# A change to a kernel

A Trainium2 kernel in raw Bass. Each change is traced through the code before it is run; then its result is given, and at the end why.

## The inputs

From the reference program:

~~~python
D_MODEL = 1024
BATCH = 1
SEQ = 512
DEPTH = 1
DEC_BATCH = 8
DEC_SEQ = 8
PAST_LEN = 2048
PAGE_SIZE = 128
H_A = 8
DH_A = D_MODEL // 16
A_W = H_A * DH_A
MOBA_BLOCK = 256
MOBA_TOPK = 3
MOBA_Q_CHUNK = 64
ROT_DIMS = DH_A // 4
ROPE_THETA = 500000.0
H_M = 4
DH_M = D_MODEL // 8
M_W = H_M * DH_M
MLSTM_CHUNK = 128
FORGET_BIAS_LO = 3.0
FORGET_BIAS_HI = 6.0
D_FF = 4 * D_MODEL
RMS_EPS = 1e-6
SPLIT_SIZES = (A_W, A_W, A_W, M_W, M_W, M_W, M_W, H_M, H_M, D_MODEL, D_MODEL)
D_IN = sum(SPLIT_SIZES)
kernel_name = 'moba_mlstm_gated_hybrid_step'
_drawn_inputs = setup_inputs
def setup_inputs(seed: int = 0) -> dict:
    key = jax.random.key(seed)
    ks = jax.random.split(key, 24)
    n_pages = PAST_LEN // PAGE_SIZE
    n_pool = (DEC_BATCH * n_pages * 5) // 4
    nrm = jax.random.normal
    f32 = jnp.float32
    x_prompt = nrm(ks[0], (BATCH, SEQ, D_MODEL), f32)
    x_sample = nrm(ks[1], (DEC_BATCH, DEC_SEQ, D_MODEL), f32)
    cache_k = nrm(ks[2], (n_pool, PAGE_SIZE, H_A, DH_A), f32)
    cache_v = nrm(ks[3], (n_pool, PAGE_SIZE, H_A, DH_A), f32)
    state_C = 0.3 * nrm(ks[4], (DEC_BATCH, H_M, DH_M, DH_M), f32)
    state_n = 0.3 * nrm(ks[5], (DEC_BATCH, H_M, DH_M), f32)
    state_m = nrm(ks[6], (DEC_BATCH, H_M), f32)
    page_table = jax.random.permutation(ks[7], n_pool)[:DEC_BATCH * n_pages].reshape(DEC_BATCH, n_pages).astype(jnp.int32)
    g_pre_mix = 1.0 + 0.05 * nrm(ks[8], (D_MODEL,), f32)
    w_in = nrm(ks[9], (D_MODEL, D_IN), f32) * D_MODEL ** -0.5
    b_if = jnp.concatenate([0.1 * nrm(ks[10], (H_M,), f32),
                            jnp.linspace(FORGET_BIAS_LO, FORGET_BIAS_HI, H_M, dtype=f32) + 0.1 * nrm(ks[11], (H_M,), f32)])
    w_attn_br = nrm(ks[12], (A_W, D_MODEL), f32) * A_W ** -0.5
    w_mlstm_br = nrm(ks[13], (M_W, D_MODEL), f32) * M_W ** -0.5
    w_out = nrm(ks[14], (D_MODEL, D_MODEL), f32) * D_MODEL ** -0.5
    g_post_mix = 1.0 + 0.05 * nrm(ks[15], (D_MODEL,), f32)
    g_pre_mlp = 1.0 + 0.05 * nrm(ks[16], (D_MODEL,), f32)
    w_up = nrm(ks[17], (D_MODEL, D_FF), f32) * D_MODEL ** -0.5
    w_down = nrm(ks[18], (D_FF, D_MODEL), f32) * D_FF ** -0.5
    g_post_mlp = 1.0 + 0.05 * nrm(ks[19], (D_MODEL,), f32)
    return {'x_prompt': x_prompt, 'x_sample': x_sample, 'cache_k': cache_k, 'cache_v': cache_v,
            'state_C': state_C, 'state_n': state_n, 'state_m': state_m, 'page_table': page_table,
            'g_pre_mix': g_pre_mix, 'w_in': w_in, 'b_if': b_if, 'w_attn_br': w_attn_br,
            'w_mlstm_br': w_mlstm_br, 'w_out': w_out, 'g_post_mix': g_post_mix, 'g_pre_mlp': g_pre_mlp,
            'w_up': w_up, 'w_down': w_down, 'g_post_mlp': g_post_mlp}
def setup_inputs(seed=0):
    import zlib
    import numpy as np
    out = dict(_drawn_inputs(seed))
    spreads = {}
    factors = {}
    for name, (base, spread) in spreads.items():
        noise = np.random.default_rng([zlib.crc32(name.encode()), seed]).standard_normal(out[name].shape)
        drawn = base * np.exp(spread * noise) if base else spread * noise
        out[name] = __import__('jax').numpy.asarray(drawn.astype(out[name].dtype))
    for name, factor in factors.items():
        out[name] = (out[name] * factor).astype(out[name].dtype)
    return out
~~~

## The kernel

This version passes the check below. Parts that the changes do not touch are left out, as marked.

~~~python
from contextlib import ExitStack, contextmanager
import concourse.bass as bass
from concourse import mybir
ALU = mybir.AluOpType
ACT = mybir.ActivationFunctionType
F32 = mybir.dt.float32
F32R = mybir.dt.float32r
I32 = mybir.dt.int32
X = mybir.AxisListType.X
NEG = -1.0e30
P = 128
D = 1024
KT = D // P
T = 512
PT = T // P
B, S = 8, 8
NS = B * S
# ... lines 18 to 21 left out
HP = HA // 2
HM, DM = 4, 128
PAGE, NPAGE = 128, 16
BLOCKS, TOPK = 8, 3
# ... lines 26 to 29 left out
CH = 512
# ... lines 31 to 37 left out
class Count:
# ... lines 39 to 41 left out
    def value(self, scale=1, plus=0):
        v = (self.base + self.n) * scale + plus
        return v if self.i is None or not self.per else self.i * (self.per * scale) + v
    def add(self, k=1):
# ... lines 46 to 49 left out
        self.eng, self.of = eng, {}
# ... lines 51 to 65 left out
        self.eng, self.sem, self.count = eng, sem, count
# ... lines 67 to 75 left out
):
# ... lines 77 to 79 left out
    R3 = R2 + 71680
# ... lines 81 to 85 left out
    def sb(name, shape, dt=F32, region=None, offset=None):
        size = 4
        for s in shape[1:]:
            size *= s
        where = at[region] if offset is None else offset
        if offset is None:
            at[region] = (where + size + 31) // 32 * 32
            assert at[region] <= tops[region], (name, at[region], tops[region])
        return nc.alloc_sbuf_tensor_at(name, shape, dt, offset=where)
# ... lines 95 to 119 left out
    fin = sb("fin", [P, TILES, D], F32, offset=R2 + 8 * HALFT * 4)
    wide = sb("wide", [P, TILES, D], F32, offset=at["R2"])
    xn = sb("xn", [P, TILES, D], F32, offset=at["R2"])
    assert at["R2"] + TILES * D * 4 <= R3
    g2B = sb("g2B", [P, D], F32, offset=R2)
    sg = sb("sg", [P, 2 * KT * NT], F32, "R3")
    at["R3"] = R3
    hid = stacked("hid", "R3", False)
    xn0 = sb("xn0", [P, TILES, D], F32, offset=R2 + 36864)
    junk = sb("junk", [P, D], F32, offset=R3)
    junk2 = sb("junk2", [P, D], F32, offset=R2 + 4096)
    at["R3"] = R3
    wo_res = pair("wo_res", [P, KT, CH], "R3")
    x = sb("x", [P, TILES, D], F32, "R4")
    at["R4"] = R4
    mlT = pair("mlT", [P, HM, NT], "R4")
    rt = [sb(f"rt{j}", [P, PT, HA, HALF], F32, "R4") for j in range(2)]
    at["R2"] = R2
# ... lines 138 to 143 left out
    nM = sb("nM", [HM, NT], F32, offset=R3)
    sC = sb("sC", [P, B * HM, DM], F32, offset=R3 + 4096)
    sCT = sb("sCT", [P, B * HM, DM], F32, offset=R3 + 20480)
    mnum = [sb(f"mnum{j}", [P, HM, DM + 1], F32, offset=R3 + 20480 + j * 2080) for j in range(2)]
    CTn = [sb(f"CTn{j}", [P, HM, DM + 1], F32, offset=R3 + 20480 + 4160 + j * 2080) for j in range(2)]
    Cst = sb("Cst", [P, HM, DM], F32, offset=R3 + 20480 + 8320)
    nst = sb("nst", [HM, DM], F32, offset=R3 + 20480 + 8320 + 2048)
# ... lines 151 to 165 left out
    kT = sb("kT", [P, HP, CH], F32, "R2")
# ... lines 167 to 174 left out
    gB = sb("gB", [P, D], F32, "RC")
    sPT = [sb("sPT0", [P, 4, P], F32, offset=at["RC"])]
    snn = sb("snn", [B, HM * DM], F32, "RC")
# ... lines 178 to 196 left out
    rinv = sb("rinv", [P, TILES], F32, "RC")
# ... lines 198 to 207 left out
    mlast = sb("mlast", [HM, PT + B], F32, "RC")
# ... lines 209 to 224 left out
    sneg = sb("sneg", [P, BLOCKS], F32, "RC")
    smx = sb("smx", [P, 1], F32, "RC")
    snx = sb("snx", [P, 1], F32, "RC")
    sbias = sb("sbias", [P, BLOCKS], F32, "RC")
    sown = sb("sown", [P, S], F32, "RC")
    snext = sb("snext", [P, S], F32, "RC")
# ... lines 231 to 236 left out
    ps = nc.alloc_psum_tensor("ps", [P, 8, CH], F32)
    def sem(name):
        if name not in names:
            names[name] = stack.enter_context(nc.semaphore(name))
        return names[name]
# ... lines 242 to 252 left out
    def w_load(eng, n, src, k=1):
# ... lines 254 to 256 left out
        eng.wait_ge(sem(f"w_split{j}"), u.value())
# ... lines 258 to 275 left out
    def w_high(eng, n, width=CH):
# ... lines 277 to 279 left out
        eng.wait_ge(sem(f"w_in{j}"), u.value(16, 16))
        eng.wait_ge(sem(f"w_used{j}"), u.value())
# ... lines 282 to 285 left out
    def w_low(eng, n, width=CH):
# ... lines 287 to 289 left out
        eng.wait_ge(sem(f"w_high{j}"), u.value(1, 1))
# ... lines 291 to 294 left out
    def take_step(eng, n):
# ... lines 296 to 298 left out
        eng.wait_ge(sem(f"w_split{j}"), u.value(1, 1))
# ... lines 300 to 304 left out
    def banks(*turns):
        free = {f"free{b}": sum(b < t for t in turns) for b in range(max(turns))}
        return free | {f"full{b}": sum(b < t - 1 for t in turns) for b in range(max(turns) - 1)}
    def fill(eng, n, b):
        eng.wait_ge(sem(f"free{b}"), n[f"free{b}"].value())
# ... lines 310 to 313 left out
    def drain(eng, n, b, last=False, kept=0):
        if last:
            eng.wait_ge(sem(f"w_used{NSLOT - 1}"), n[f"slot{NSLOT - 1}"].value(1, -(kept // NSLOT)))
        else:
            eng.wait_ge(sem(f"full{b}"), n[f"full{b}"].value(1, 1))
            n[f"full{b}"].add()
    def drained(ins, n, b):
        ins.then_inc(sem(f"free{b}"), 1)
# ... lines 322 to 326 left out
    def w_high_kept(eng, n, dst, k):
# ... lines 328 to 330 left out
        eng.wait_ge(sem(f"w_in{j}"), u.value(16, 16))
        eng.activation(dst[0][:, k, :], w32[:, j, :], ACT.Copy).then_inc(sem(f"w_high{j}"), 1)
        u.add()
        c.n += 1
    def w_low_kept(eng, n, dst, k):
# ... lines 336 to 338 left out
        eng.wait_ge(sem(f"w_high{j}"), u.value(1, 1))
# ... lines 340 to 367 left out
    def tokens_chunk(eng, n, left, kt, ready=None, side=None):
# ... lines 369 to 391 left out
    def features_chunk(eng, n, right, kt, nts=4, early=()):
# ... lines 393 to 396 left out
        for k, half in parts:
# ... lines 398 to 417 left out
    def first_act(eng, n):
        eng.wait_ge(sem("filled"), FILLS)
        eng.activation(sqe[:, 0:1], eps[:, :], ACT.Sqrt).then_inc(sem("root"), 1)
        for t in range(TILES + 2):
            if t < TILES:
                r = rows(t)
                eng.wait_ge(sem(f"x_in{t}"), 16)
                eng.activation(junk[0:r, :], x[0:r, t, :], ACT.Square, accum_out=ssq[0:r, t:t + 1])\
                   .then_inc(sem("squares"), 1)
                eng.wait_ge(sem("squares"), t + 1)
# ... lines 428 to 448 left out
    def norm_tile(eng, tag, e, t, src, dst, gain):
        r = rows(t)
        eng.wait_ge(sem("rms"), tag * TILES + e + 1)
        eng.reciprocal(rinv[0:r, t:t + 1], rms[0:r, t:t + 1]).then_inc(sem("rinv"), 1)
        eng.wait_ge(sem("rinv"), tag * TILES + e + 1)
        eng.scalar_tensor_tensor(out=dst[0:r, t, :], in0=src[0:r, t, :], scalar=rinv[0:r, t:t + 1],
                                 in1=gain[0:r, :], op0=ALU.mult, op1=ALU.mult).then_inc(sem("normed"), 1)
    def keep_busy(eng, b, times):
        for _ in range(times):
            eng.transpose(ps[:, b, 0:P], ident[:, :], ident[:, :])
# ... lines 459 to 476 left out
    def first_half_in(eng):
        for t in range(3):
            for j in range(2):
                eng.wait_ge(sem(f"free{first_bank(t, j)}"), 1)
    def second_half_in(eng):
        eng.wait_ge(sem("free7"), 1)
        for b in (1, 3, 5):
            eng.wait_ge(sem(f"free{b}"), 2)
# ... lines 485 to 488 left out
    def first_high(eng, n, t):
        for j in range(2):
            b = first_bank(t, j)
            drain(eng, n, b)
            eng.activation(turned(t, j, hT[0]), in_bank(t, b), ACT.Copy).then_inc(sem("turned_high"), 1)
# ... lines 494 to 504 left out
    def all_out(eng, n):
        for b in range(8):
            eng.wait_ge(sem(f"free{b}"), n[f"free{b}"].value())
# ... lines 508 to 529 left out
        order = Order(eng, sem("masked"), n_masks)
# ... lines 531 to 547 left out
    def load_x(eng, tag, after=None):
# ... lines 549 to 553 left out
    def load_g(eng, g, name="g_in"):
        eng.dma_start(gB[:, :], g.rearrange("(a n) -> a n", a=1).broadcast_to([P, D])).then_inc(sem(name), 16)
# ... lines 556 to 585 left out
    def pe_project(eng, n):
        first_half_in(eng)
        features_chunk(eng, n, hT, KT, early={0: lambda: first_turn(eng, n, PT), EARLY - 1: lambda: second_half_in(eng)})
        pe_gates_in(eng, n)
        for b in (5, 6, 7):
            eng.wait_ge(sem(f"free{b}"), n[f"free{b}"].value())
# ... lines 592 to 598 left out
    def copy_tokens(eng, n, dst, mine):
        low = n["low_part"]
        for t in range(TILES):
            if t == PT and mine == 0:
                drain(eng, n, t, True)
                eng.activation(dst(t), ps[LOW, t, :], ACT.Copy).then_inc(sem("low_part"), 1)
# ... lines 605 to 607 left out
            if t == PT:
                eng.wait_ge(sem("low_part"), low.value(1, 1))
# ... lines 610 to 650 left out
    def dve_tokens(eng, n, first):
# ... lines 652 to 664 left out
        eng.wait_ge(sem("low_part"), low.value(1, 1))
# ... lines 666 to 677 left out
    def chunk_out(eng, first, tiles=range(TILES)):
        for t in tiles:
            eng.wait_ge(sem(f"free{t}"), FREE0[t] + 1 + (t >= 3) + TOKEN_CHUNKS.index(first) + 1)
    FREE0 = [1, 2, 1, 2, 1, 2, 0, 1]
    def act_project(eng, n):
        for _ in range(KT):
            w_high(eng, n)
        for b in range(8):
            if b % 2 == 0:
                drain(eng, n, b)
                drained(eng.activation(qmT[:, b // 2, 0:HALFT], ps[:, b, 0:HALFT], ACT.Copy), n, b)
# ... lines 689 to 693 left out
        for h in range(2):
            drain(eng, n, 3 + h, h == 1)
            c = slice(h * HALFT, (h + 1) * HALFT)
            eng.activation(rf[:, c], ps[32:32 + HM, 3 + h, 0:HALFT], ACT.Copy).then_inc(sem("r_in"), 1)
# ... lines 698 to 731 left out
        order = Order(eng, sem("rotated"), Count())
        for which, first in enumerate((QA, KA)):
# ... lines 734 to 801 left out
    GROUPS = NPAGE // 4
    ALL_GROUPS = B * GROUPS
# ... lines 804 to 916 left out
        for which in range(2):
# ... lines 918 to 942 left out
    def act_prompt(eng, n):
# ... lines 944 to 950 left out
        def turned(u):
            w = (SLOTS[u][1] + 1) * P
            eng.wait_ge(sem("a_pv"), u)
            for h2 in range(2):
                eng.wait_ge(sem("a_prT_ps"), 2 * u + h2 + 1)
                eng.activation(prT[:, h2, 0:w], ps[:, 4 + h2, 0:w], ACT.Copy).then_inc(sem("a_prT"), 1)
        def queries(i):
            eng.wait_ge(sem("a_turned"), 2 * i + 1)
            eng.wait_ge(sem("a_scores"), 8 * (i - 1) if i >= 2 else 0)
            eng.activation(QT[:, i % 2, :], ps[:, 7, :], ACT.Copy).then_inc(sem("a_qT"), 1)
        def out(i):
            eng.wait_ge(sem("a_pv"), 4 * i + 4)
            eng.activation(attT[0][:, i, 0:T], ps[:, 6, :], ACT.Copy).then_inc(sem("a_high"), 1)
        queries(0)
        eng.wait_ge(sem("d_out"), 48)
# ... lines 966 to 978 left out
    def dve_prompt(eng, n):
        order = Order(eng, sem("a_steps"), Count())
        def maxima(u):
            qt = SLOTS[u][1]
            for h2 in range(2):
# ... lines 984 to 987 left out
                eng.tensor_scalar(anx[:, h2:h2 + 1], amx[:, h2:h2 + 1], -SC, None, ALU.mult).then_inc(sem("a_max"), 1)
# ... lines 989 to 1004 left out
        for dst, which in ((QTs, 0), (KTs, 1)):
# ... lines 1006 to 1038 left out
    def m_emptied(eng, use):
        eng.wait_ge(sem(f"m_free{m_bank(use)}"), M_USES.index(use) // 3 + 1)
# ... lines 1041 to 1046 left out
    def pe_mlstm(eng):
# ... lines 1048 to 1110 left out
        eng.wait_ge(sem("d_C_in"), 16)
        for g in range(B):
            state_turn(g)
            if g == B - 1:
                eng.wait_ge(sem("d_n_in"), 16)
# ... lines 1116 to 1170 left out
        for g in range(B):
            m_emptied(eng, f"CT{g}")
        m_emptied(eng, "se0")
        for half in "ab":
# ... lines 1175 to 1184 left out
        m_emptied(eng, "sqk")
        eng.wait_ge(sem("s_qn"), 1)
        eng.matmul(ps[:, b, 0:HM * NS], ones[0:NS, :], sA[0:NS, :, :].rearrange("p h n -> p (h n)"),
                   start=True, stop=False)
# ... lines 1189 to 1194 stand in the diff
                       start=(h == 0), stop=False)
        picked = ident[:, :].rearrange("p (j n) -> p j n", n=32)[:, :, 0:S]
        for half in "ab":
            m_emptied(eng, f"sqC{half}")
            for q in range(4):
                h = 2 * (half == "b") + q // 2
# ... lines 1201 to 1206 stand in the diff
        yield
        numerator(0)
# ... lines 1209 to 1217 left out
        b = m_take(eng, "sn")
        mm = eng.matmul(ps[0:B, b, :], same[:, :, 0], km[0:NS, PT].rearrange("p h d -> p (h d)"),
                        start=True, stop=True)
        m_full(mm, "sn")
# ... lines 1222 to 1272 left out
    def act_mlstm(eng):
# ... lines 1274 to 1289 left out
        def out_high(c):
            b = m_read(eng, f"hT{c}")
            eng.activation(mlT[0][:, :, c * P:(c + 1) * P], heads_of(b, P), ACT.Copy).then_inc(sem("m_high"), 1)
# ... lines 1293 to 1311 left out
        m_emptied(eng, "sgap")
# ... lines 1313 to 1317 left out
        m_freed(eng.activation(se1[:, :, :], heads_of(b, NS), ACT.Copy), "se1")
# ... lines 1319 to 1328 left out
        m_freed(eng.activation(sqC[:, 0], ps[:, b, :], ACT.Copy), "sqCa")
        yield
        b = m_read(eng, "sden")
# ... lines 1332 to 1337 stand in the diff
        yield
        yield
        eng.wait_ge(sem("free4"), FREE0[PT] + 1 + 1 + 3)
# ... lines 1341 to 1343 left out
        yield
        m_emptied(eng, "soT")
# ... lines 1346 to 1359 stand in the diff
        out_high(0)
        yield
# ... lines 1362 to 1386 left out
        eng.dma_start(m_prompt.rearrange("a h -> h a"), mlast[:, PT - 1:PT]).then_inc(sem("m_out"), 16)
        yield
    def dve_mlstm(eng):
        order = Order(eng, sem("m_steps"), Count())
# ... lines 1391 to 1464 left out
        eng.scalar_tensor_tensor(out=r1[:, :], in0=rf[:, :], scalar=-1.0, in1=rf[:, :], op0=ALU.mult, op1=ALU.min)\
# ... lines 1466 to 1468 left out
        order(eng.scalar_tensor_tensor(out=rf[:, :], in0=rf[:, :], scalar=0.0, in1=r1[:, :],
                                       op0=ALU.min, op1=ALU.subtract))
# ... lines 1471 to 1517 left out
        m_freed(eng.tensor_tensor(sq[:, :, :, 0:S], heads_of(b, NS).rearrange("p h (g s) -> p h g s", s=S),
                                  qmT[:, :, T:NT].rearrange("p h (g s) -> p h g s", s=S), ALU.mult), "se0")
# ... lines 1520 to 1522 left out
        m_freed(eng.tensor_tensor(sA[0:NS, :, :], heads_of(b, NS, NS), sA[0:NS, :, :], ALU.mult), "sqk")
# ... lines 1524 to 1534 left out
        yield
        m_emptied(eng, "sden")
        m_emptied(eng, "se1")
# ... lines 1538 to 1543 stand in the diff
        state(0)
        yield
        yield
# ... lines 1547 to 1554 left out
        b = m_read(eng, "sn")
        for h in range(HM):
            ins = eng.scalar_tensor_tensor(out=snn[:, h * DM:(h + 1) * DM], in0=snn[:, h * DM:(h + 1) * DM],
                                           scalar=sdecT[:, h:h + 1], in1=ps[0:B, b, h * DM:(h + 1) * DM],
                                           op0=ALU.mult, op1=ALU.add)
        m_freed(ins, "sn")
        divide(0)
        yield
        m_emptied(eng, "snum")
        b = m_read(eng, "soT")
        m_freed(eng.tensor_tensor(sml[:, :, :], heads_of(b, NS), sden[:, :, :], ALU.mult), "soT")
# ... lines 1566 to 1605 left out
        m_freed(eng.tensor_copy(nst[:, :], ps[0:HM, b, 0:P]), "Cb")
        yield
    def pool_mlstm(eng):
# ... lines 1609 to 1614 stand in the diff
                          sq[:, :, :, 0:S],
                          snT[:, :, :].unsqueeze(3).broadcast_to([P, HM, B, S]), ALU.mult).then_inc(sem("s_qn"), 1)
        m_emptied(eng, "gt")
        m_emptied(eng, "gts")
        m_emptied(eng, "skT")
        eng.tensor_tensor(km[0:NS, PT], km[0:NS, PT], wide_of(gt[0:NS, PT, 3, :], DM), ALU.mult)\
           .then_inc(sem("s_k"), 1)
        eng.wait_ge(sem("s_k"), 1)
        def keys_by_batch(h):
            eng.tensor_tensor(skw[h % 2][:, :, :], km[0:NS, PT, h, :].unsqueeze(1).broadcast_to([NS, B // 2, DM]),
                              same4[:, :].unsqueeze(2).broadcast_to([NS, B // 2, DM]), ALU.mult)\
               .then_inc(sem("s_kw"), 1)
        def weigh(c):
            m_emptied(eng, f"kT{c}")
            eng.tensor_tensor(km[:, c], km[:, c], wide_of(gt[:, c, 3, :], DM), ALU.mult).then_inc(sem("m_kw"), 1)
        keys_by_batch(0)
        keys_by_batch(1)
        for g in range(B):
            m_emptied(eng, f"CT{g}")
            own = sC[:, g * HM:(g + 1) * HM, :]
            eng.tensor_tensor(own, own, wide_of(e3b[:, PT + g, :], DM), ALU.mult).then_inc(sem("s_decayed"), 1)
        weigh(0)
        for h in range(2, HM):
# ... lines 1638 to 1645 stand in the diff
            page = eng.value_load(pt_sb[0:1, bass.ds(b * NPAGE + g * 4 + j, 1)],
                                  min_val=0, max_val=pool.shape[0] - 1)
            eng.dma_start(ring[:, 4 * (g % 2) + j, :], flat[bass.ds(page, 1), :, :].rearrange("a p n -> (a p) n"))\
               .then_inc(sem(f"{arrived}{g % 2}"), 16)
    def sp_decode(eng, n):
        for s in range(DSLOTS):
            if s + 2 < ALL_GROUPS:
                eng.wait_ge(sem("k_free"), s + 1)
                pages(eng, cache_k, kring, "k_in", (s + 2) // GROUPS, (s + 2) % GROUPS)
# ... lines 1655 to 1657 left out
        for half in range(2):
            eng.memset(spow[:, half * (NS // 2):(half + 1) * (NS // 2)], 0.0).then_inc(sem("v_free"), 1)
    def pool_values(eng):
# ... lines 1661 to 1665 left out
        with eng.Fori(0, B) as b:
            for g in range(GROUPS):
                eng.wait_ge(sem("v_free"), b * GROUPS + g + 1)
                pages(eng, cache_v, vring, "v_in", b, g)
    def pe_decode(eng, n, main):
# ... lines 1671 to 1684 stand in the diff
                                start=True, stop=True)
            mm.then_inc(sem("p_S_ps"), 1)
# ... lines 1687 to 1699 left out
        def own_turn(b):
            eng.wait_ge(sem("p_own"), b + 1)
            eng.wait_ge(sem("p_sown"), min(b + 2, B))
            eng.transpose(ps[0:NS, 7, 2 * P:3 * P], spow[:, :], ident[:, :]).then_inc(sem("p_ownT_ps"), 1)
        def values(m):
            b, g = m // GROUPS, m % GROUPS
# ... lines 1706 to 1728 left out
        for s in range(DSLOTS):
# ... lines 1730 to 1734 left out
            if VALS <= s < ALL_GROUPS + VALS:
                probs_turn(s - VALS)
            if s % GROUPS == 0 and s < ALL_GROUPS:
                own(s // GROUPS)
            if s % GROUPS == 2 and VALS <= s:
                if (s - VALS) // GROUPS < B:
                    own_turn((s - VALS) // GROUPS)
            if s % GROUPS == 3 and s >= GROUPS + VALS + 1:
                out_turn((s - GROUPS - VALS - 1) // GROUPS)
            for _ in range(pieces_in(s)):
                next(main)
            if s < ALL_GROUPS:
                keys_turn(s, 2)
                keys_turn(s, 3)
            if VALS <= s < ALL_GROUPS + VALS:
# ... lines 1750 to 1752 left out
    def out_cols(dst, b, g):
        return dst[g, :, T + b * S:T + (b + 1) * S]
# ... lines 1755 to 1760 stand in the diff
                eng.wait_ge(sem("p_kT_ps"), 3 * m + 1)
# ... lines 1762 to 1768 stand in the diff
            g = m % GROUPS
            eng.activation(sS[:, g * CH:(g + 1) * CH], ps[:, 4, :], ACT.Copy).then_inc(sem("p_S"), 1)
        def exps(m):
            b, g = m // GROUPS, m % GROUPS
            if g == 0:
                eng.wait_ge(sem("p_bias"), b + 1)
                eng.wait_ge(sem("p_total"), b)
            eng.wait_ge(sem("p_PT_ps"), max(m - 1, 0))
            for k in range(2):
                c = slice(k * 2 * PAGE, (k + 1) * 2 * PAGE)
                eng.activation(sP[m % 2][:, c], sS[:, g * CH:(g + 1) * CH][:, c], ACT.Exp,
                               bias=sbias[:, 2 * g + k:2 * g + k + 1], scale=SC,
                               accum_out=srs[:, 2 * g + k:2 * g + k + 1]).then_inc(sem("p_exp"), 1)
            if g == 0:
                eng.activation(spow[:, b * S:(b + 1) * S], sown[:, :], ACT.Exp, bias=snx[:, :], scale=SC,
                               accum_out=srs[:, BLOCKS:BLOCKS + 1]).then_inc(sem("p_own"), 1)
        def probs(m):
            eng.wait_ge(sem("p_PT_ps"), m + 1)
            eng.wait_ge(sem("v_free"), m + 1)
            eng.activation(sPT[m % 2][:, :, :], ps[:, 5, :].rearrange("p (j n) -> p j n", n=P), ACT.Copy)\
               .then_inc(sem("p_PT"), 1)
        def out(o):
            eng.wait_ge(sem("p_OT_ps"), o + 1)
            for k in range(2):
                g = slice(k * DH, (k + 1) * DH)
                eng.activation(out_cols(attT[0], o, g), turned_out(k), ACT.Copy).then_inc(sem("p_high"), 1)
        eng.wait_ge(sem("v_free"), 2)
        for s in range(DSLOTS):
            if EXPS <= s < ALL_GROUPS + EXPS:
                exps(s - EXPS)
            act_gates(eng, n, A_SLOTS + s - 1)
            if 1 <= s <= ALL_GROUPS:
                scores(s - 1)
            if s < ALL_GROUPS:
                keys(s, 0)
            if VALS <= s < ALL_GROUPS + VALS:
                probs(s - VALS)
            if s % GROUPS == 3 and s >= GROUPS + VALS + 1:
# ... lines 1807 to 1812 stand in the diff
        order = Order(eng, sem("p_steps"), Count())
        def queries(k):
            eng.wait_ge(sem("p_S_ps"), max(GROUPS * (k - 1), 0))
# ... lines 1816 to 1820 left out
        def keys(m, h):
            if h == 1:
                eng.wait_ge(sem("p_kT_ps"), 3 * m + 2)
# ... lines 1824 to 1830 stand in the diff
            eng.wait_ge(sem("p_sown"), k + 1)
            order(eng.tensor_reduce(smax[:, BLOCKS:BLOCKS + 1], snext[:, :], X, ALU.max))
        def reduce(m):
            g = m % GROUPS
            s = sS[:, g * CH:(g + 1) * CH].rearrange("p (n k) -> p n k", k=2 * PAGE)
            eng.wait_ge(sem("p_S"), m + 1)
# ... lines 1837 to 1845 stand in the diff
            order(eng.tensor_tensor(seq[:, :, :], of_m, of_n, ALU.is_equal))
            order(eng.tensor_tensor(seq[:, :, :], seq[:, :, :], earlier[:, :, :], ALU.mult))
            order(eng.tensor_tensor(scmp[:, :, :], of_m, of_n, ALU.is_gt))
            order(eng.tensor_tensor(scmp[:, :, :], scmp[:, :, :], seq[:, :, :], ALU.add))
            order(eng.tensor_reduce(srank[:, :], scmp[:, :, :], X, ALU.add))
            order(eng.tensor_scalar(sneg[:, :], srank[:, :], TOPK - 0.5, NEG, ALU.is_gt, ALU.mult))
# ... lines 1852 to 1859 stand in the diff
        def total(b):
            eng.wait_ge(sem("p_exp"), BLOCKS * b + BLOCKS)
            eng.wait_ge(sem("p_own"), b + 1)
            order(eng.tensor_reduce(srt[:, :], srs[:, :], X, ALU.add))
            eng.reciprocal(sri[:, :], srt[:, :]).then_inc(sem("p_total"), 1)
        def divide(b):
# ... lines 1866 to 1868 left out
            eng.tensor_scalar(sO[:, :], ps[:, 6, 0:P], sri[:, :], None, ALU.mult).then_inc(sem("p_O"), 1)
# ... lines 1870 to 1880 left out
        for s in range(DSLOTS):
            if s % GROUPS == 2 and s >= GROUPS + VALS:
                divide((s - GROUPS - VALS) // GROUPS)
            dve_branches(eng, n, A_SLOTS + s - 1)
            if s < ALL_GROUPS:
                keys(s, 1)
            if 1 <= s <= ALL_GROUPS:
# ... lines 1888 to 1904 stand in the diff
                w_low(eng, n)
    def branch_out(eng, n, i):
# ... lines 1907 to 1911 left out
        drained(eng.scalar_tensor_tensor(out=sg_at(KT + f, h), in0=sg_at(KT + f, h), scalar=1.0, in1=ps[:, h, 0:HALFT],
                                         op0=ALU.add, op1=ALU.mult), n, h)
# ... lines 1914 to 1930 left out
        for half, _ in enumerate(kept_tiles(eng, n, uT, wo_res)):
# ... lines 1932 to 1947 left out
    def act_merge(eng, n):
        for f in range(KT):
            w_high(eng, n)
            for h in range(2):
                skip(n, h, h == 1)
                eng.wait_ge(sem("u_sum"), 2 * f + h + 1)
                eng.activation(uT[0][:, f, h * HALFT:(h + 1) * HALFT], u_at(f, h), ACT.Copy, scale=0.5)\
# ... lines 1955 to 1959 left out
        def squares(t, c, e):
            drain(eng, n, t, t == PT and c == 0, KT)
            if t < PT:
                eng.wait_ge(sem("mix_sq"), c * PT + e)
                eng.activation(junk2[:, 0:CH], ps[:, t, :], ACT.Square, accum_out=(sq0, sq1)[c][:, t:t + 1])\
                   .then_inc(sem("mix_sq"), 1)
            else:
                eng.activation(wide[0:NS, PT, c * CH:(c + 1) * CH], ps[LOW, PT, :], ACT.Copy)\
                   .then_inc(sem("low_part"), 1)
                n["low_part"].add()
            n[f"free{t}"].add()
# ... lines 1971 to 1978 stand in the diff
                eng.activation(junk2[0:NS, :], wide[0:NS, PT, :], ACT.Square, accum_out=sq1[0:NS, PT:TILES])\
                   .then_inc(sem("mix_sq"), 1)
            eng.wait_ge(sem("mix_sq"), PT + e + 1)
            eng.activation(rms[0:r, t:t + 1], sq1[0:r, t:t + 1], ACT.Sqrt,
                           bias=sqe[:, t:t + 1] if t < PT else eps[0:r, :], scale=1.0 / D).then_inc(sem("mix_rms"), 1)
        def rms_of_x(e):
            t = ORDER[e]
            r = rows(t)
            eng.wait_ge(sem("x_sum"), e + 1)
            eng.activation(junk2[0:r, :], x[0:r, t, :], ACT.Square, accum_out=ssq[0:r, t:t + 1])\
               .then_inc(sem("squares"), 1)
            eng.wait_ge(sem("squares"), TILES + e + 1)
            eng.wait_ge(sem("mix_rinv"), e + 1)
            eng.activation(rms[0:r, t:t + 1], ssq[0:r, t:t + 1], ACT.Sqrt, bias=eps[0:r, :], scale=1.0 / D)\
               .then_inc(sem("rms"), 1)
        for t in range(TILES):
            squares(t, 0, t)
        eng.wait_ge(sem("mix_sq"), PT)
        eng.activation(sqe[:, 0:PT], sq0[:, 0:PT], ACT.Identity, bias=eps[:, :], scale=1.0 / D)\
           .then_inc(sem("mix_sqe"), 1)
# ... lines 1999 to 2004 stand in the diff
            if e == 2:
                for _ in range(EARLY_UP):
# ... lines 2007 to 2010 left out
    def mixed_high(eng, n, e):
        t = ORDER[e]
        for j in range(2):
            b = mixed_bank(e, j)
            drain(eng, n, b)
            eng.activation(turned(t, j, h2T[0]), in_bank(t, b), ACT.Copy).then_inc(sem("turned_high"), 1)
            n[f"free{b}"].add()
    def mixed_low(eng, n, e):
        t = ORDER[e]
        for j in range(2):
            b = mixed_bank(e, j)
            eng.wait_ge(sem("turned_high"), 2 * TILES + 2 * e + j + 1)
            n[f"full{b}"].add()
            if t == PT:
                eng.tensor_tensor(low_samples(h2T)[:, 4 * j:4 * j + 4, :], in_bank(t, b),
                                  turned(t, j, h2T[0]).bitcast(F32), ALU.subtract)
            drained(eng.tensor_tensor(turned(t, j, h2T[1]), in_bank(t, b), turned(t, j, h2T[0]).bitcast(F32),
                                      ALU.subtract), n, b)
    def half_less(eng, out, twice, high):
        return eng.scalar_tensor_tensor(out=out, in0=twice, scalar=0.5, in1=high.bitcast(F32),
                                        op0=ALU.mult, op1=ALU.subtract)
    def dve_merge(eng, n):
# ... lines 2033 to 2036 left out
        for f in range(KT):
            w_low(eng, n)
            for h in range(2):
# ... lines 2040 to 2045 left out
                eng.wait_ge(sem(f"free{h}"), n[f"free{h}"].value())
# ... lines 2047 to 2056 left out
        def evicted(t, c, e):
            half = slice(c * CH, (c + 1) * CH)
            if t < PT:
                eng.wait_ge(sem("mix_sq"), c * PT + e + 1)
                skip(n, t)
                n[f"free{t}"].n -= 1
                drained(eng.tensor_tensor(wide[:, t, half], ps[:, t, :], gB[:, half], ALU.mult), n, t)
            else:
                low = n["low_part"]
                eng.wait_ge(sem("low_part"), low.value(1, 1))
                low.add()
                if c:
                    n[f"full{t}"].add()
                drained(eng.tensor_tensor(wide[0:NS, PT, half], ps[0:NS, PT, :], wide[0:NS, PT, half], ALU.add), n, t)
        for t in range(TILES):
            evicted(t, 0, t)
# ... lines 2073 to 2079 stand in the diff
            eng.wait_ge(sem(f"x_back{t}"), 16)
            if t < PT:
# ... lines 2082 to 2098 stand in the diff
        mixed_low(eng, n, TILES - 2)
        norm_tile(eng, 1, TILES - 1, ORDER[TILES - 1], x, xn, g2B)
        mixed_low(eng, n, TILES - 1)
    FB = FF // D
# ... lines 2103 to 2105 left out
    def sp_mlp(eng, n):
        def body(i, last):
            for c in range(2):
                for k in range(KT):
                    w_load(eng, n, w_up[k * P:(k + 1) * P, i * D + c * CH:i * D + (c + 1) * CH])
            for c in range(2):
                for k in range(KT):
                    w_load(eng, n, w_down[i * D + k * P:i * D + (k + 1) * P, c * CH:(c + 1) * CH])
        mlp_passes(body)
    def pe_mlp(eng, n):
        def body(i, last):
# ... lines 2117 to 2120 left out
                for _ in kept_tiles(eng, n, hid, wd_res):
                    pass
# ... lines 2123 to 2129 stand in the diff
            keep_busy(eng, 1, 12)
            for b in (3, 7):
                eng.wait_ge(sem(f"free{b}"), n[f"free{b}"].value())
        for b, later in ((5, 1), (6, 0), (7, 0)):
            eng.wait_ge(sem(f"free{b}"), n[f"free{b}"].value() - later)
        mlp_passes(body)
    def act_mlp(eng, n):
        def body(i, last):
            for c in range(2):
                for _ in range(KT - (EARLY_UP - AHEAD if i == c == 0 else 0)):
                    w_high(eng, n)
                for b in range(9):
# ... lines 2142 to 2145 left out
                    if b >= 1:
# ... lines 2147 to 2149 left out
                        eng.activation(hid[0][:, k, (u % 2) * HALFT:(u % 2 + 1) * HALFT], rl[:, u, :], ACT.Copy)\
# ... lines 2151 to 2163 left out
        def squares(t, c):
            r = rows(t)
            n[f"free{t}"].add()
            eng.wait_ge(sem(f"free{t}"), n[f"free{t}"].value())
            eng.activation(junk2[0:r, 0:CH], wide[0:r, t, c * CH:(c + 1) * CH], ACT.Square,
                           accum_out=(sq0, sq1)[c][0:r, t:t + 1]).then_inc(sem("out_sq"), 1)
# ... lines 2170 to 2182 left out
    def dve_mlp(eng, n):
        def body(i, last):
            for c in range(2):
                for _ in range(KT - (EARLY_UP - AHEAD if i == c == 0 else 0)):
                    w_low(eng, n)
                for b in range(9):
                    if b < 8:
                        eng.wait_ge(sem(f"free{b}"), n[f"free{b}"].value(1, 1))
                        skip(n, b, b == 7)
                        eng.tensor_tensor(rl[:, b, :], rl[:, b, :], rl[:, b, :], ALU.mult).then_inc(sem("hid_sq"), 1)
# ... lines 2193 to 2214 left out
        def summed(t, c, by_steps, kept=0):
# ... lines 2216 to 2219 left out
            else:
# ... lines 2221 to 2223 left out
                eng.wait_ge(sem("low_part"), low.value())
# ... lines 2225 to 2228 left out
        for e, t in enumerate(ORDER):
            r = rows(t)
            summed(t, 1, False)
            eng.wait_ge(sem(f"free{t}"), n[f"free{t}"].value())
            eng.tensor_tensor(fin[0:r, t, :], wide[0:r, t, :], gB[0:r, :], ALU.mult).then_inc(sem("out_gain"), 1)
            eng.wait_ge(sem("out_rms"), e + 1)
            eng.reciprocal(rinv[0:r, t:t + 1], rms[0:r, t:t + 1]).then_inc(sem("out_rinv"), 1)
            eng.wait_ge(sem("out_rinv"), e + 1)
            eng.wait_ge(sem("out_gain"), e + 1)
            eng.scalar_tensor_tensor(out=x[0:r, t, :], in0=fin[0:r, t, :], scalar=rinv[0:r, t:t + 1], in1=x[0:r, t, :],
                                     op0=ALU.mult, op1=ALU.add).then_inc(sem("x_sum"), 1)
    def sp_out(eng):
        for e, t in enumerate(ORDER):
            eng.wait_ge(sem("x_sum"), TILES + e + 1)
# ... lines 2243 to 2249 left out
        eng.wait_ge(sem("d_out"), 48)
    with stack:
# ... lines 2252 to 2263 left out
        def _(eng):
# ... lines 2265 to 2273 left out
            eng.dma_start(g2B[:, :], g_pre_mlp.rearrange("(a n) -> a n", a=1).broadcast_to([P, D]))\
# ... lines 2275 to 2278 left out
            eng.memset(wide[:, :, :], 0.0).then_inc(sem("y_zero"), 1)
        @block.scalar
        def _(eng):
            n = Counts(eng)
            load_g(eng, g_pre_mix, "g_first")
            eng.dma_start(bif[:, :], b_if.rearrange("(a p) -> p a", p=HM), allow_slow_non_contiguous=True)\
               .then_inc(sem("small_in"), 16)
            eng.dma_start(rot[:, :, :], rotary.rearrange("(t p) n -> p t n", p=P)).then_inc(sem("small_in"), 16)
            eng.dma_start(pt_sb[:, :], page_table.rearrange("(a b) n -> a (b n)", a=1)).then_inc(sem("small_in"), 16)
            eng.dma_start(smb[:, :], state_m.rearrange("b h -> h b"), allow_slow_non_contiguous=True)\
# ... lines 2289 to 2296 stand in the diff
            act_merge(eng, n)
            act_mlp(eng, n)
# ... lines 2299 to 2321 left out
    half = HALF
# ... lines 2323 to 2347 left out
~~~

## The check

Each version is built for the chip and then run in the instruction-level simulator with its race detector on. The run must end, and the outputs must be finite and agree with the reference within bounds. A version can fail by a data race, a semaphore race, a deadlock, NaN or inf, wrong values, a read of memory that it has not written, or a refusal by the build. The simulator fills memory that was never written with NaN and refuses most reads of bytes that still belong to an earlier tile.

## Change 1, to the kernel above

~~~diff
--- before.py
+++ after.py
@@ -1189,6 +1189,7 @@
         mm = eng.matmul(ps[:, b, 0:HM * NS], ones[:, :], sqn[:, :, :].rearrange("p h n -> p (h n)"),
                         start=False, stop=True)
         m_full(mm, "sden")
+        yield
         b = m_take(eng, "snum")
         for h in range(HM):
             eng.matmul(ps[:, b, h * NS:(h + 1) * NS], vm[0:NS, PT, h, 0:DM], sA[0:NS, h, :],
@@ -1201,6 +1202,8 @@
                 c = h * NS + (q % 2) * 4 * S
                 mm = eng.matmul(ps[:, b, c:c + 4 * S], sqC[:, int(half == "b"), q * P:(q + 1) * P], picked,
                                 start=False, stop=(half == "b" and q == 3))
+            if half == "a":
+                yield
         m_full(mm, "snum")
         yield
         sample_update(0)
@@ -1332,6 +1335,8 @@
         m_freed(eng.activation(sden[:, :, :], heads_of(b, NS), ACT.Abs), "sden")
         yield
         yield
+        yield
+        yield
         numerator(0)
         yield
         yield
@@ -1346,14 +1351,6 @@
         eng.activation(mlT[0][:, :, T:NT], sml[:, :, :], ACT.Copy).then_inc(sem("s_high"), 1)
         yield
         numerator(1)
-        for h in range(HM):
-            for k in range(2):
-                m_emptied(eng, f"sup{h}{k}")
-        eng.dma_start(C_sample.rearrange("b h d e -> d (b h) e"), sC[:, :, :]).then_inc(sem("d_out"), 16)
-        m_emptied(eng, "sn")
-        eng.dma_start(n_sample.rearrange("b h e -> b (h e)"), snn[:, :]).then_inc(sem("d_out"), 16)
-        eng.dma_start(m_sample.rearrange("b h -> h b"), mlast[:, PT:PT + B], allow_slow_non_contiguous=True)\
-           .then_inc(sem("d_out"), 16)
         yield
         yield
         yield
@@ -1538,6 +1535,8 @@
         order(eng.tensor_tensor(sden[:, :, :], sden[:, :, :], se1[:, :, :], ALU.max))
         order(eng.reciprocal(sden[:, :, :], sden[:, :, :]))
         yield
+        yield
+        yield
         b = m_read(eng, "snum")
         ins = eng.tensor_tensor(sden[:, :, :], heads_of(b, NS), sden[:, :, :], ALU.mult)
         m_freed(ins, "snum")
@@ -1609,6 +1608,9 @@
         eng.wait_ge(sem("turned_high"), 2 * TILES)
         eng.memset(rowsX[:, :], 0.0).then_inc(sem("r_zero"), 1)
         eng.memset(sq[:, :, :, :], 0.0).then_inc(sem("q_zero"), 1)
+        eng.wait_ge(sem("w_used3"), 1)
+        eng.dma_start(sC[:, :, :], state_C.rearrange("b h d e -> d (b h) e")).then_inc(sem("d_C_in"), 16)
+        eng.dma_start(snn[:, :], state_n.rearrange("b h e -> b (h e)")).then_inc(sem("d_n_in"), 16)
         m_emptied(eng, "nT")
         m_emptied(eng, "se0")
         eng.tensor_tensor(sqn[:, :, :].rearrange("p h (g s) -> p h g s", s=S),
@@ -1638,8 +1640,17 @@
             m_emptied(eng, f"sup{h - 2}0")
             m_emptied(eng, f"sup{h - 2}1")
             keys_by_batch(h)
-        for c in range(1, PT):
-            weigh(c)
+        weigh(1)
+        weigh(2)
+        for h in range(HM):
+            for k in range(2):
+                m_emptied(eng, f"sup{h}{k}")
+        eng.dma_start(C_sample.rearrange("b h d e -> d (b h) e"), sC[:, :, :]).then_inc(sem("d_out"), 16)
+        m_emptied(eng, "sn")
+        eng.dma_start(n_sample.rearrange("b h e -> b (h e)"), snn[:, :]).then_inc(sem("d_out"), 16)
+        eng.dma_start(m_sample.rearrange("b h -> h b"), mlast[:, PT:PT + B], allow_slow_non_contiguous=True)\
+           .then_inc(sem("d_out"), 16)
+        weigh(3)
     def pages(eng, pool, ring, arrived, b, g):
         flat = pool.rearrange("n p h d -> n p (h d)")
         for j in range(4):
@@ -1671,14 +1682,14 @@
         def keys_turn(m, h):
             if h == 0:
                 eng.wait_ge(sem(f"k_in{m % 2}"), 64 * (m // 2) + 64)
-            eng.wait_ge(sem("p_kT_act" if h % 2 == 0 else "p_kT_dve"), 2 * m + h // 2)
+            eng.wait_ge(sem("p_kT_even" if h % 2 == 0 else "p_kT_odd"), 2 * m + h // 2)
             for j in range(4):
                 mm = eng.transpose(ps[:, 2 + h % 2, j * P:(j + 1) * P],
                                    kring[:, (m % 2) * 4 + j, h * P:(h + 1) * P], ident[:, :])
             mm.then_inc(sem("p_kT_ps" if h < HP - 1 else "k_free"), 1)
         def scores(m):
-            eng.wait_ge(sem("p_kT_act"), 2 * m + 2)
-            eng.wait_ge(sem("p_kT_dve"), 2 * m + 2)
+            eng.wait_ge(sem("p_kT_even"), 2 * m + 2)
+            eng.wait_ge(sem("p_kT_odd"), 2 * m + 2)
             eng.wait_ge(sem("p_S"), m)
             for h in range(HP):
                 mm = eng.matmul(ps[32 * h:32 * h + 32, 4, :], qb[:, (m // GROUPS) % 2, h, :], kT[:, h, :],
@@ -1755,6 +1766,8 @@
     def turned_out(k):
         g = slice(k * DH, (k + 1) * DH)
         return ps[g, 7, 3 * P:4 * P].rearrange("p (h n) -> p h n", n=32)[:, :, k * S:(k + 1) * S]
+    def lent(s):
+        return s % GROUPS == 0 and s >= GROUPS
     def act_decode(eng, n):
         def keys(m, h):
             if h == 0:
@@ -1762,7 +1775,10 @@
             else:
                 eng.wait_ge(sem("p_kT_ps"), 3 * m + 3)
             eng.wait_ge(sem("p_S_ps"), m)
-            eng.activation(kT[:, h, :], ps[:, 2, :], ACT.Copy).then_inc(sem("p_kT_act"), 1)
+            eng.activation(kT[:, h, :], ps[:, 2, :], ACT.Copy).then_inc(sem("p_kT_even"), 1)
+        def last_keys(m):
+            eng.wait_ge(sem("k_free"), m + 1)
+            eng.activation(kT[:, 3, :], ps[:, 3, :], ACT.Copy).then_inc(sem("p_kT_odd"), 1)
         def scores(m):
             eng.wait_ge(sem("p_S_ps"), m + 1)
             eng.wait_ge(sem("p_exp"), max(2 * (m - GROUPS + 1), 0))
@@ -1807,6 +1823,8 @@
                 out((s - GROUPS - VALS - 1) // GROUPS)
             if s < ALL_GROUPS:
                 keys(s, 2)
+                if lent(s):
+                    last_keys(s)
             for _ in steps_in(A_SLOTS + s):
                 w_high(eng, n)
     def dve_decode(eng, n):
@@ -1824,7 +1842,7 @@
             else:
                 eng.wait_ge(sem("k_free"), m + 1)
             eng.wait_ge(sem("p_S_ps"), m)
-            eng.tensor_copy(kT[:, h, :], ps[:, 3, :]).then_inc(sem("p_kT_dve"), 1)
+            eng.tensor_copy(kT[:, h, :], ps[:, 3, :]).then_inc(sem("p_kT_odd"), 1)
         def own(k):
             eng.wait_ge(sem("p_own_ps"), k + 1)
             eng.tensor_tensor(snext[:, :], ps[:, 7, P:P + S], ownmask[:, :], ALU.add).then_inc(sem("p_sown"), 1)
@@ -1837,9 +1855,7 @@
             order(eng.tensor_reduce(ssum[:, 2 * g:2 * g + 2], s, X, ALU.add))
             order(eng.tensor_reduce(smax[:, 2 * g:2 * g + 2], s, X, ALU.max))
         def choose(k):
-            eng.wait_ge(sem("p_own"), k)
             eng.wait_ge(sem("p_exp"), BLOCKS * k)
-            order(eng.tensor_copy(sown[:, :], snext[:, :]))
             full = [P, BLOCKS, BLOCKS]
             of_n = ssum[:, :].unsqueeze(2).broadcast_to(full)
             of_m = ssum[:, :].unsqueeze(1).broadcast_to(full)
@@ -1852,8 +1868,12 @@
             order(eng.tensor_tensor(smax[:, 0:BLOCKS], smax[:, 0:BLOCKS], sneg[:, :], ALU.add))
             order(eng.tensor_reduce(smx[:, :], smax[:, :], X, ALU.max))
             order(eng.tensor_scalar(snx[:, :], smx[:, :], -SC, None, ALU.mult))
+            eng.tensor_scalar(sbias[:, :], sneg[:, :], snx[:, :], None, ALU.add).then_inc(sem("p_bias"), 1)
+        def own_ready(k):
+            eng.wait_ge(sem("p_own"), k)
+            eng.wait_ge(sem("p_ownT_ps"), k)
+            order(eng.tensor_copy(sown[:, :], snext[:, :]))
             order(eng.memset(spow[:, :], 0.0))
-            eng.tensor_scalar(sbias[:, :], sneg[:, :], snx[:, :], None, ALU.add).then_inc(sem("p_bias"), 1)
         def own_probs(b):
             eng.wait_ge(sem("p_ownT_ps"), b + 1)
             eng.tensor_copy(spowT[:, :], ps[0:NS, 7, 2 * P:3 * P]).then_inc(sem("p_ownT"), 1)
@@ -1888,17 +1908,19 @@
                 reduce(s - 1)
             if s % GROUPS == 2 and VALS <= s and (s - VALS) // GROUPS < B:
                 own_probs((s - VALS) // GROUPS)
-            if s < ALL_GROUPS:
+            if s < ALL_GROUPS and not lent(s):
                 keys(s, 3)
             if s % GROUPS == 0 and s >= GROUPS:
+                if s <= ALL_GROUPS:
+                    choose(s // GROUPS - 1)
                 if s >= GROUPS + EXPS - 1 and (s - GROUPS) // GROUPS - 1 < B:
                     total((s - GROUPS) // GROUPS - 1)
-                if s <= ALL_GROUPS:
-                    choose(s // GROUPS - 1)
             if s % GROUPS == 0 and s < ALL_GROUPS:
                 own(s // GROUPS)
             if s % GROUPS == 3 and s >= GROUPS + VALS + 1:
                 out((s - GROUPS - VALS - 1) // GROUPS)
+            if s % GROUPS == 3 and s < ALL_GROUPS:
+                own_ready(s // GROUPS)
             if s % GROUPS == 3 and s < ALL_GROUPS - 1:
                 queries(s // GROUPS + 1)
             for _ in steps_in(A_SLOTS + s):
@@ -1971,8 +1993,8 @@
         def rms_of_mixed(e):
             t = ORDER[e]
             r = rows(t)
-            squares(t, 1, e)
             if t < PT:
+                squares(t, 1, e)
                 eng.wait_ge(sem("mix_sqe"), 1)
             else:
                 eng.wait_ge(sem(f"free{PT}"), n[f"free{PT}"].value())
@@ -1999,6 +2021,8 @@
         for e in range(TILES):
             if e >= 1:
                 rms_of_x(e - 1)
+            if e == PT:
+                squares(PT, 1, PT)
             if e >= 2:
                 mixed_high(eng, n, e - 2)
             rms_of_mixed(e)
@@ -2073,7 +2097,11 @@
         def added(e):
             t = ORDER[e]
             r = rows(t)
-            evicted(t, 1, e)
+            if t < PT:
+                evicted(t, 1, e)
+            else:
+                eng.wait_ge(sem(f"free{t}"), n[f"free{t}"].value())
+                eng.tensor_tensor(xn[0:r, t, :], wide[0:r, t, :], gB[0:r, :], ALU.mult).then_inc(sem("mix_gain"), 1)
             eng.wait_ge(sem("mix_rms"), e + 1)
             eng.reciprocal(rinv[0:r, t:t + 1], rms[0:r, t:t + 1]).then_inc(sem("mix_rinv"), 1)
             eng.wait_ge(sem("mix_rinv"), e + 1)
@@ -2082,17 +2110,20 @@
                 eng.scalar_tensor_tensor(out=x[:, t, :], in0=wide[:, t, :], scalar=rinv[:, t:t + 1], in1=x[:, t, :],
                                          op0=ALU.mult, op1=ALU.add).then_inc(sem("x_sum"), 1)
             else:
-                eng.scalar_tensor_tensor(out=wide[0:r, t, :], in0=wide[0:r, t, :], scalar=rinv[0:r, t:t + 1],
-                                         in1=gB[0:r, :], op0=ALU.mult, op1=ALU.mult).then_inc(sem("mix_gain"), 1)
                 eng.wait_ge(sem("mix_gain"), 1)
-                eng.tensor_tensor(x[0:r, t, :], x[0:r, t, :], wide[0:r, t, :], ALU.add).then_inc(sem("x_sum"), 1)
+                eng.scalar_tensor_tensor(out=x[0:r, t, :], in0=xn[0:r, t, :], scalar=rinv[0:r, t:t + 1],
+                                         in1=x[0:r, t, :], op0=ALU.mult, op1=ALU.add).then_inc(sem("x_sum"), 1)
         eng.wait_ge(sem("g2_in"), 16)
         for e in range(TILES):
             if e >= 1:
                 norm_tile(eng, 1, e - 1, ORDER[e - 1], x, xn, g2B)
-            if e >= 2:
+            if e == PT:
+                evicted(PT, 1, PT)
+            if e >= 2 and e != PT - 1:
                 mixed_low(eng, n, e - 2)
             added(e)
+            if e == PT - 1:
+                mixed_low(eng, n, e - 2)
             if e == 2:
                 for _ in range(EARLY_UP):
                     w_low(eng, n)
@@ -2123,7 +2154,6 @@
             else:
                 tokens_chunk(eng, n, hid, KT)
         def last_turn():
-            keep_busy(eng, 7, 8)
             mixed_turn(eng, n, TILES - 1)
             for b in (5, 1):
                 eng.wait_ge(sem(f"free{b}"), n[f"free{b}"].value())
@@ -2289,8 +2319,6 @@
                .then_inc(sem("small_in"), 16)
             first_act(eng, n)
             constants_ready(eng)
-            eng.dma_start(sC[:, :, :], state_C.rearrange("b h d e -> d (b h) e")).then_inc(sem("d_C_in"), 16)
-            eng.dma_start(snn[:, :], state_n.rearrange("b h e -> b (h e)")).then_inc(sem("d_n_in"), 16)
             act_project(eng, n)
             act_prompt(eng, n)
             act_decode(eng, n)
~~~

### Trace

1. The diff, hunk by hunk.
 - `pe_mlstm`: one yield after `sden`, one after half "a" of `snum`.
 - `act_mlstm`: two yields before `numerator(0)`; three output DMAs (`sC`, `snn`, `mlast`; semaphore `d_out`) removed.
 - `dve_mlstm`: two yields before the read of `snum`.
 - `pool_mlstm`: `w_used3` wait and input DMAs of `sC`, `snn`; output DMAs placed between `weigh(2)` and `weigh(3)`.
 - Decode: `p_kT_act`/`p_kT_dve` become `p_kT_even`/`p_kT_odd`; ACT's `last_keys` copies bank 3 into `kT[:, 3]` in `lent` slots.
 - `choose` loses its `sown` copy and `spow` memset to `own_ready`; `choose` goes before `total`.
 - `act_merge`: second-half `squares` of tile PT moves earlier.
 - `dve_merge`: `evicted(PT, 1, PT)` moves, one `mixed_low` moves, and the gain product now goes into `xn` before the `mix_rms` wait.
 - `pe_mlp`: `keep_busy` on bank 7 removed. Scalar block: `sC`, `snn` loads removed.

2. Yields. PE, ACT and DVE each gain two: PE at `sden` and `snum`, ACT before `numerator(0)`, DVE before `snum`. PE's `numerator(0)` and DVE's `state(0)` shift by the same two. Bank order comes from `M_USES`, which is unchanged. The driver that steps the generators is left out; the printed lines show no mismatch.

3. Could the later loads of `sC` and `snn` be read too early? PE waits `d_C_in` 16 before `state_turn(g)` and `d_n_in` 16 for the last turn. Pool's decay of `sC` waits `m_emptied(eng, f"CT{g}")`, behind those turns; DVE's `snn` update comes behind `m_read(eng, "sn")`. The semaphores still count 16 each. That closes.

4. Are the output DMAs safe on Pool? They wait on all eight `sup{h}{k}` and on `sn`, the same list ACT had. `sPT0` shares its address with `snn`, but `act_prompt` still has `eng.wait_ge(sem("d_out"), 48)`, met by exactly three DMAs. In `pool_mlstm`, only `weigh(3)` is behind them. The writer of `mlast` is left out.

5. Can two engines incrementing `p_kT_odd` meet one wait in two ways? Take m=4, a lent slot. DVE's h=1 copy brings it to 9. PE's `keys_turn(4, 3)` waits for 9 and then increments `k_free` to 5; ACT's `last_keys(4)` waits 5 and brings `p_kT_odd` to 10. PE's `keys_turn(5, 1)` waits 10 before DVE can copy again. The increments form a chain. Overwriting `kT[:, 3]` needs `p_S_ps` at 4, which ACT waited for in `keys(4, 2)` just before. At m=3 and m=31 DVE does both copies. Closed.

6. `own_ready(k)` runs in slot 4k+3. It waits `p_own` k (own exponent of batch k-1 done with `sown`, `snx`) and `p_ownT_ps` k (PE done with `spow`). For k=0 both are 0; the initial memsets of `spow` precede because ACT waits `v_free` 2 before any `p_S`, and DVE's `reduce(0)` waits `p_S` 1. `own(k+1)` rewrites `snext` only in slot 4k+4. Last trip, s=31, k=7: `choose(7)` follows in slot 32.

7. Does `choose(k)` overwrite `snx` under the own exponent? `own_ready(k)` one slot earlier already waited `p_own` k, and `p_exp` 8k covers `sbias`. `total(k-1)` waits the same 8k, so the swap adds no cycle; `exps` still waits both `p_bias` and `p_total`.

8. Merge, movement of tile PT. `ORDER` is left out; the diff treats e=4 as tile 4. At e=4 ACT runs `rms_of_x(3)`, `squares(PT, 1, PT)`, `mixed_high(2)`, `rms_of_mixed(4)`. DVE runs `norm_tile(3)`, `evicted(PT, 1, PT)`, `mixed_low(2)`, `added(4)`. `evicted` waits `low_part` from `squares`; `mixed_low(2)` waits ACT's `mixed_high(2)`; ACT then waits `free4`, supplied by `evicted`. No cycle there. At e=3 only `mixed_low(1)` follows `added(3)`, on other banks.

9. Who owns the bytes of `xn[0:r, PT]` when the new product is written? The allocations read `wide = sb("wide", [P, TILES, D], F32, offset=at["R2"])` and, on the next line, `xn = sb("xn", [P, TILES, D], F32, offset=at["R2"])`. `sb` advances `at[region]` only if `offset is None`, so both have one address and one shape. `xn[0:64, 4, :]` is `wide[0:64, 4, :]`, bytes 16384 to 20479 of each partition's tensor.

10. Who else uses those bytes at that moment? ACT, in `rms_of_mixed(4)`, waits `free4` at its full count and issues `eng.activation(junk2[0:NS, :], wide[0:NS, PT, :], ACT.Square, ...)`, incrementing `mix_sq`. DVE, in `added(4)`, waits `free4` at the same count and issues `eng.tensor_tensor(xn[0:r, t, :], wide[0:r, t, :], gB[0:r, :], ALU.mult)`. The same `evicted` increment releases both.

11. Does another wait order the DVE write behind the ACT read? `mixed_low(2)` waits `turned_high`, whose ACT increments come before the Square. `wait_ge(sem("mix_rms"), e + 1)`, which follows the Square through `mix_sq` 9 and the root, stands after the product. In the old code the in-place write came behind that wait. ACT's Square waits nothing from `mix_gain` either. The Trainium skill's overview says engines run in parallel and synchronize only through semaphores, so an SBUF read on ACT and a write on DVE of the same 64 rows are unordered. Depending on timing, the square sum would take gained values.

12. The rest briefly. The new final `scalar_tensor_tensor` waits `mix_gain` 1, `mix_rinv` and `x_back4`, so its own inputs are ready. Removing `keep_busy(eng, 7, 8)` takes out writes without increments; `mixed_turn` follows directly.

13. Weighing: decode handoffs and moved DMAs close on named waits. The unclosed fault is the `xn`/`wide` alias, present on every schedule as a missing order between an ACT read and a DVE write. It does not block progress, so the race detector should report it before any value comparison. The forecast is a data race in the merge.

Verdict before the run: it fails with a data race (chance of passing: 4 in 100).

### Result

The version failed with a data race.

~~~text
RaceCondition: Single-core race (core 0)
WRITE(xn_62) without proper synchronization with prior op READ(wide_61) which is Activation instruction #614, but this WRITE is only synchronized with Activation instructions through #613.
Prior Instruction I-4616 : ACT Activation wait:S[free4]>=11 out=[dt.float32@junk2_68_set:[[1024, 64], [1, 1024]], dt.float32@sq1_139_set+4:[[5, 64], [1, 1]]] in=[dt.float32@wide_61_set+4096:[[5120, 64], [1, 1024]], 0, 1, 0] func=ActivationFunctionType.Square  update:S[mix_sq]++1
Current Instruction I-7241 : DVE TensorTensor wait:S[free4]>=11 out=[dt.float32@xn_62_set+4096:[[5120, 64], [1, 1024]]] in=[dt.float32@wide_61_set+4096:[[5120, 64], [1, 1024]], dt.float32@gB_119_set:[[1024, 64], [1, 1024]]] op=AluOpType.mult  update:S[mix_gain]++1
~~~

## Trying a fix

Steps 9 to 11 found it: the WRITE is DVE I-7241 into xn_62, the prior READ is Activation I-4616 (#614) of wide_61; both wait free4 at 11. DVE must also wait for that Square's mix_sq increment, the ninth, before the product.

~~~diff
--- before.py
+++ after.py
@@ -2102,4 +2102,5 @@
             else:
                 eng.wait_ge(sem(f"free{t}"), n[f"free{t}"].value())
+                eng.wait_ge(sem("mix_sq"), PT + e + 1)
                 eng.tensor_tensor(xn[0:r, t, :], wide[0:r, t, :], gB[0:r, :], ALU.mult).then_inc(sem("mix_gain"), 1)
             eng.wait_ge(sem("mix_rms"), e + 1)
~~~

The four prompt tiles give mix_sq eight increments over both halves, and the Square gives the ninth, so PT + e + 1 = 9 orders the product behind that read. The Square needs only the earlier eviction, so no cycle arises, and the product still precedes the mix_rms wait. The remaining risk is a hidden fault in the moved DMAs, the decode handoff or the left-out bank choices; the trace closed most of these. Chance of passing: 84 in 100.

The patched version passed the check.

The pass confirms that the product, placed behind the ninth `mix_sq` increment, no longer conflicts with the Square; the patched version was not run on a chip. The patch cures the fault. It gives up the overlap of product and Square, while the product may still run beside the root. "DVE must also wait" is too strong: with `xn` and `wide` sharing bytes a wait is needed, but a product buffer of its own would also do.

## Why change 1 failed

Two names whose allocations overlap share those bytes, so a write through one must be ordered, by one wait or a chain of waits, after every other engine's read of the old bytes through the other. The offsets come from the allocation lines, the missing order from the code and the message. Before the change, the `mix_rms` wait protected these lines.

A chip can be harmed too: the Trainium skill's architecture overview calls unsynced access to the same memory a real hazard. A square sum over partly gained rows could follow, depending on timing (not run).

The trace in hindsight. The forecast was right, and steps 9 to 11 decided it; they hold. Recounted: tile 4 starts at 4 × 1024 × 4 = 16384 bytes and ends at 20479; `p_kT_odd` reaches 8 after m=3, then 9 and 10 at m=4; `mix_sq` has 8 increments from the prompt tiles and reaches 9 with the Square. Step 2 rested on the unseen driver, step 4 on the unseen writer of `mlast`, step 8 on the unseen `ORDER` and, for "on other banks", the unseen `mixed_bank`; the 64 partitions and the element offset in the message support tile 4 being the sample tile. The patched version keeps the moved DMAs, the decode handoffs and the removed `keep_busy`, so in the simulator those doubts are settled by its pass.

To carry over. When a write is moved ahead of a wait or sent to another named buffer, compare the allocation offsets and sizes of the names, and check that the remaining waits still order the write behind every other engine's earlier reads and writes of those bytes.
